# Decoder layers: delta-rule mixer, feed-forward, windowed attention, convolution and gated embedding

A Trainium2 kernel in raw Bass, and a series of changes to it. Each change is traced through the code, then its result is given.

The kernel runs a chain of layers over 256 tokens and 2048 features, held as 16 tiles of 128 partitions. SyncE streams weight units into a ring of four slots, TensorE multiplies them into PSUM banks 0 to 3, and ScalarE or VectorE evacuates each bank and raises `tile_free`. The mixer layer works in four chunks of 64 tokens: it builds masked pair matrices, inverts them by forward substitution on VectorE, and carries a state from chunk to chunk. Large buffers are placed at fixed SBUF offsets and shared by phases that follow one another. Every hand-over between engines is ordered by named counting semaphores, and VectorE orders its own dependent instructions through the `own` chain or by waiting on a count that it raised itself.

## The inputs

The reference program's inputs, by name, type and shape:

~~~text
x: float32 [1, 256, 2048]
c: float32 [1, 2048]
ada_w: float32 [2048, 12288]
ada_b: float32 [12288]
ada_table: float32 [1, 12288]
norm_mix_pre: float32 [1, 2048]
norm_mix_post: float32 [1, 2048]
norm_ffn_pre: float32 [1, 2048]
norm_ffn_post: float32 [1, 2048]
rwkv_mu: float32 [1, 6, 2048]
rwkv_w_rkv: float32 [1, 3, 2048, 2048]
rwkv_w0: float32 [1, 2048]
rwkv_w1: float32 [1, 2048, 96]
rwkv_w2: float32 [1, 96, 2048]
rwkv_a0: float32 [1, 2048]
rwkv_a1: float32 [1, 2048, 96]
rwkv_a2: float32 [1, 96, 2048]
rwkv_v0: float32 [0, 2048]
rwkv_v1: float32 [0, 2048, 64]
rwkv_v2: float32 [0, 64, 2048]
rwkv_g1: float32 [1, 2048, 256]
rwkv_g2: float32 [1, 256, 2048]
rwkv_k_k: float32 [1, 2048]
rwkv_k_a: float32 [1, 2048]
rwkv_r_k: float32 [1, 32, 64]
rwkv_ln_w: float32 [1, 2048]
rwkv_ln_b: float32 [1, 2048]
rwkv_w_o: float32 [1, 2048, 2048]
ssm_w_in: float32 [0, 2048, 10304]
ssm_conv_w: float32 [0, 4, 6144]
ssm_conv_b: float32 [0, 6144]
ssm_dt_bias: float32 [0, 64]
ssm_a_log: float32 [0, 64]
ssm_d: float32 [0, 64]
ssm_norm: float32 [0, 4096]
ssm_w_out: float32 [0, 4096, 2048]
ffn_w_in: float32 [1, 2048, 11008]
ffn_conv_w: float32 [1, 3, 11008]
ffn_conv_b: float32 [1, 11008]
ffn_w_out: float32 [1, 5504, 2048]
p_2: float32 [1, 1, 256, 256]
norm_gain_2: float32 [1, 2048]
w_in_2: float32 [1, 2048, 6656]
q_norm_gain_2: float32 [1, 64]
k_norm_gain_2: float32 [1, 64]
attn_sinks_2: float32 [1, 16]
conv_w_2: float32 [1, 3, 1024]
w_out_2: float32 [1, 2048, 2048]
ple_gate_norm_gain_2: float32 [1, 2048]
w_ple_gate_2: float32 [1, 2048, 2048]
b_ple_gate_2: float32 [1, 2048]
w_ple_proj_2: float32 [1, 256, 2048]
ple_norm_gain_2: float32 [1, 2048]
~~~

## The kernel

This version passes the check below. Parts that the changes do not touch are left out, as marked.

~~~python
from contextlib import ExitStack
import numpy as np
import concourse.bass as bass
from concourse import mybir
F32 = mybir.dt.float32
F32R = mybir.dt.float32r
ACT = mybir.ActivationFunctionType
ALU = mybir.AluOpType
AX_X = mybir.AxisListType.X
D = 2048
S = 256
P = 128
NT = D // P
TT = S // P
CH = 64
NCH = S // CH
HD = 64
NH = D // HD
LORA = 96
FF = 5504
FT = FF // P
RING = 4
BANKS = 4
E05 = float(np.exp(-0.5))
RMS_EPS, GN_EPS, NEG = 1e-6, 64e-5, -1e30
ROT, THETA, WINDOW = 16, 500000.0, 128
QH, KVH = 16, 4
PHASES = [("w1", 1, 1, 1, 0), ("w2", 1, NT, NT, 0), ("a1", 1, 1, 1, 0), ("a2", 1, NT, NT, 0), ("g1", 2, 2, 2, 0),
# ... lines 29 to 32 left out
UNIT, TILE, STEP, HALF = {}, {}, {}, {}
HALF_STEPS = []
# ... lines 35 to 39 left out
WB = 4
PARAM_COLS = [("ada_b", 96), ("ada_t", 96), ("n_mix_pre", NT), ("n_mix_post", NT), ("n_ffn_pre", NT),
# ... lines 42 to 45 left out
CONST_COLS = [("ident", P), ("gmask", P), ("smask", S), ("blk2", 2), ("cen", P), ("ones", 1),
              ("eps", 2), ("cos", S), ("sin", S), ("perm", P), ("amask", 3 * P)]
def columns(cols):
    at, n = {}, 0
    for name, w in cols:
        at[name] = (n, n + w)
        n += w
    return at, n
PCOL, NPARAM = columns(PARAM_COLS)
CCOL, NCONST = columns(CONST_COLS)
# ... lines 56 to 84 left out
    def __init__(self, eng, sem):
        self.eng, self.sem, self.n, self.it, self.per = eng, sem, 0, None, 0
    def add(self, ins):
        self.n += 1
        ins.then_inc(self.sem, 1)
    def __call__(self, ins):
        self.add(ins)
        self.sync()
    def sync(self):
        self.eng.wait_ge(self.sem, self.n if self.it is None else self.it * self.per + self.n)
    def loop(self, n, per):
        with self.eng.Fori(0, n) as it:
            self.it, self.per, start = it, per, self.n
            yield it
            assert self.n - start == per, (self.n - start, per)
        self.it, self.n = None, start + n * per
def build(nc, t, out, stage=99, dbg=None):
    with ExitStack() as ctx:
        def sb(name, shape):
            return ctx.enter_context(nc.sbuf_tensor(name, shape, F32))
        def sem(name):
            return ctx.enter_context(nc.semaphore(name))
        def param(name, i=None, n=1):
            a, b = PCOL[name]
            return prm[:, a:b] if i is None else prm[:, a + i:a + i + n]
        def param_at(name, off, i):
            return prm[:, bass.ds(PCOL[name][0] + off + i, 1)]
        def const(name):
            return cst[:, slice(*CCOL[name])]
# ... lines 114 to 130 left out
        pend = sb("pend", [P, NT, NCH])
        tmp = sb("tmp", [P, 1024])
        base = nc.sbuf_base
        def place(name, kib, shape, dt=F32):
            return nc.alloc_sbuf_tensor_at(name, shape, dt, offset=base + int(kib * 1024))
        mixb = place("mixb", 0, [P, NT, S])
        cum = place("cum", 16, [P, NT, S])
        bk_t = place("bk", 32, [P, 8192])
        ar_t = place("ar", 64, [P, 8192])
        zb = place("zb", 96, [P, 4096])
        cb = place("cb", 112, [P, D])
        h = place("h", 120, [P, NT, S])
        mixa = place("mixa", 136, [P, NT, S])
        xlo = place("xlo", 0, [P, NT, S], F32R)
        xhi = place("xhi", 16, [P, NT, S], F32R)
        whi = place("whi", 32, [P, WB, 1024], F32R)
        wlo = place("wlo", 48, [P, WB, 1024], F32R)
        yhi = place("yhi", 64, [P, NT, S], F32R)
        ylo = place("ylo", 80, [P, NT, S], F32R)
        hidhi = place("hidhi", 64, [P, FT, S], F32R)
# ... lines 151 to 163 left out
        ps = ctx.enter_context(nc.psum_tensor("ps", [P, 8, 512], F32))
# ... lines 165 to 170 left out
        sprd = sem("sprd")
        gate_e = sem("gate_e")
        ld_ada = [[sem(f"ld_ada{q}_{j}") for j in range(4)] for q in range(3)]
        landed = [sem(f"landed{j}") for j in range(RING)]
        pe_step = sem("pe_step")
        tile_free = sem("tile_free")
        ada_used = sem("ada_used")
        mod_rdy = sem("mod_rdy")
        silu_c = sem("silu_c")
        dve_own = sem("dve_own")
        mix_a = sem("mix_a")
        mix_b = sem("mix_b")
        h_rdy = sem("h_rdy")
        xn_rdy = sem("xn_rdy")
        rms_sq = [sem(f"rms_sq{k}") for k in range(7)]
        rms_sum = sem("rms_sum")
        rms_root = sem("rms_root")
        rms_rec = sem("rms_rec")
        rms_bc = sem("rms_bc")
        lora_act = sem("lora_act")
        cum_rdy = sem("cum_rdy")
        hs_sum = sem("hs_sum")
        hs_max = sem("hs_max")
        hs_root = sem("hs_root")
        hs_rec = sem("hs_rec")
        hs_bc = sem("hs_bc")
        hs_used = sem("hs_used")
        pw_rdy = sem("pw_rdy")
        kf_rdy = sem("kf_rdy")
        bk_rdy = sem("bk_rdy")
        gab_mm = sem("gab_mm")
        gab_rdy = sem("gab_rdy")
        gab_tr = sem("gab_tr")
        pair_rdy = sem("pair_rdy")
        inv_rdy = sem("inv_rdy")
        rexp = sem("rexp")
        ar_rdy = sem("ar_rdy")
        c_g, e_g = sem("c_g"), sem("e_g")
# ... lines 209 to 214 left out
        c_s, e_s = sem("c_s"), sem("e_s")
        bonp = sem("bonp")
        bon_sum = sem("bon_sum")
        bon_cp = sem("bon_cp")
        cen_mm = sem("cen_mm")
        cen_ev = sem("cen_ev")
        gn_bc = sem("gn_bc")
        gn_m1 = sem("gn_m1")
        gn_ln = sem("gn_ln")
        x_done = sem("x_done")
        cv_act = sem("cv_act")
        cv_silu = sem("cv_silu")
        hid_rdy = sem("hid_rdy")
        st_out = sem("st_out")
        w_hi = sem("w_hi")
        w_lo = sem("w_lo")
        y_hi = sem("y_hi")
        y_lo = sem("y_lo")
        x_hi = sem("x_hi")
        x_lo = sem("x_lo")
        x_spill = sem("x_spill")
        x_back = sem("x_back")
        cv_hi = sem("cv_hi")
        cz = sem("cz")
        at = {n: sem("at_" + n) for n in ("sum", "root", "rec", "bc", "nrm", "cp", "rot", "qk", "sc", "sce",
                                          "max", "exp", "es", "pr", "tr", "tre", "pv", "gs", "cc")}
        block = ctx.enter_context(nc.Block())
        bk_f, ar_f = bk_t[:], ar_t[:]
        bk = bk_f.rearrange("p (i c a t) -> p i c a t", i=NT, c=NCH, a=2)
        ar = ar_f.rearrange("p (i c a t) -> p i c a t", i=NT, c=NCH, a=2)
        bkv = bk_f.rearrange("p (n a t) -> p n a t", a=2, t=CH)
        arv = ar_f.rearrange("p (n a t) -> p n a t", a=2, t=CH)
        yc = h
        xr = mixa
        ada4 = bk_f.rearrange("p (s n) -> p s n", s=4)
        ada2 = zb[:].rearrange("p (s n) -> p s n", s=2)
        pt = sg
        gs = mixb[:].rearrange("p i s -> p (i s)").rearrange("p (n t) -> p n t", t=P)
        flat_h = h[:].rearrange("p i s -> p (i s)")
        bkt = flat_h[:, 0:2048].rearrange("p (i m) -> p i m", m=P)
        tt_ = flat_h[0:CH, 2048:4096].rearrange("p (n t) -> p n t", t=CH)
        flat_c = cum[:].rearrange("p i s -> p (i s)")
        rr = flat_c[0:CH, 0:2048]
        uv = flat_c[:, 2048:4096]
        pair = zb[:].rearrange("p (t s) -> p t s", s=CH)
        st = tmp[:].rearrange("p (i v) -> p i v", v=HD)
        gab = mixb[0:CH].rearrange("p i s -> p (i s)").rearrange("p (n t) -> p n t", t=CH // 2)
        gab4 = gab.rearrange("p (c i e) t -> p c i e t", c=NCH, e=2)
        gs4 = gs.rearrange("p (i e) t -> p i e t", e=2)
        def split64(a):
            return a.rearrange("p (c t) -> p c t", t=CH)
        def bk_tile(i, a):
            return bkv[:, bass.ds(i * NCH, NCH), a, :]
        def ar_tile(i, a):
            return arv[:, bass.ds(i * NCH, NCH), a, :]
        MIX = {"r": 0, "k": 1, "v": 2, "w": 3, "a": 4, "g": 5}
        MIX_BUF = {"w": mixa, "a": mixb, "g": mixa, "k": mixb, "r": mixa, "v": mixb}
        ADA_PARTS = [(0, 32, 4), (32, 64, 2), (64, 96, 2)]
        def ada_slot(part, j):
            return (ada4 if part == 0 else ada2)[:, j, :]
        @block.sync
        def _(sp):
            sp.dma_start(cb[:], t["c"]).then_inc(ld_c, 16)
            sp.dma_start(cst[:], t["const"]).then_inc(ld_par, 16)
            sp.dma_start(prm[:], t["param"]).then_inc(ld_par, 16)
            sp.dma_start(mixa[:].rearrange("p i s -> p (i s)"), t["x"]).then_inc(ld_x, 16)
            def load(u, src, width, it=None, parts=P):
                sp.dma_start(ring[0:parts, u % RING, 0:width], src).then_inc(landed[u % RING], 16)
            released = {}
            for name, nu, _, ns, split in PHASES:
# ... lines 285 to 287 left out
            def stream(name, src, n, split=True):
                b = UNIT[name]
                rounds = n // RING
                for k in range(RING):
                    sp.wait_ge(*released[b + k - RING])
                    load(b + k, src[k], 2048)
                if rounds > 1:
# ... lines 295 to 304 left out
            def few(name, srcs, parts=P):
                b = UNIT[name]
                for k, src in enumerate(srcs):
                    if b + k >= RING:
                        sp.wait_ge(*released[b + k - RING])
                    load(b + k, src, src.shape[1], parts=parts)
# ... lines 311 to 353 left out
        def _(pool):
            def ada(part):
                lo, hi, n = ADA_PARTS[part]
                def load(j, it):
                    src = t["ada"][lo + j] if it is None else \
                        t["ada"][bass.ds(it * n + (lo + j), 1)].rearrange("o p n -> (o p) n")
                    pool.dma_start(ada_slot(part, j), src).then_inc(ld_ada[part][j], 16)
# ... lines 361 to 369 left out
            for q in range(4):
                pool.wait_ge(rexp, q + 1)
                r4 = arv[:, 16 * q:16 * q + 16, 1, :]
                nc.gpsimd.tensor_tensor(r4, r4, px[:, :, 1:CH + 1], ALU.mult).then_inc(ar_rdy, 1)
            pool.wait_ge(c_tt, NCH)
            ada(2)
        @block.tensor
        def _(pe):
            mm = nc.tensor.matmul
            ident = const("ident")
            def rms(k, sq, phase=None):
                if phase:
                    pe.wait_ge(tile_free, TILE[phase] + NT)
# ... lines 383 to 393 left out
                m.then_inc(rms_bc, 1)
            def unit_in(u, it=None, rounds=1):
                v = 16 * (u // RING + 1)
                pe.wait_ge(landed[u % RING], v if it is None else it * (16 * rounds) + v)
            def bank_free(tile, it=None, per=BANKS):
                if tile >= BANKS:
                    pe.wait_ge(tile_free, tile + 1 - BANKS if it is None else it * per + (tile + 1 - BANKS))
            def k_tiles(w, act, bank, n=NT, m=P):
                for k in range(n):
                    last = mm(ps[0:m, bank, 0:S], w[:, k * m:(k + 1) * m], act[:, k, :],
                              start=k == 0, stop=k == n - 1)
                return last
            def project(name, act, n):
                u0, t0 = UNIT[name], TILE[name]
                def one(k, it):
                    unit_in(u0 + k, it)
                    bank_free(t0 + k, it)
                    k_tiles(ring[:, (u0 + k) % RING], act, (t0 + k) % BANKS).then_inc(pe_step, 1)
                with pe.Fori(0, n // 4) as it:
                    for k in range(4):
                        one(k, it)
                for k in range(n // 4 * 4, n):
                    one(k, None)
            def half_in(name, j, it=None, rounds=1):
                v = HALF[name] + j + 1
                pe.wait_ge(w_lo, v if it is None else it * (8 * rounds) + v)
                return (HALF[name] + j) % WB
            def split_tiles(slot, n, xh, xl, k0, bank, first, last):
                for k in range(n):
                    w_h, w_l = whi[:, slot, k * P:(k + 1) * P], wlo[:, slot, k * P:(k + 1) * P]
                    mm(ps[:, bank, 0:S], w_h, xh(k0 + k), start=first and k == 0, stop=False)
                    mm(ps[:, bank, 0:S], w_h, xl(k0 + k), start=False, stop=False)
                    m = mm(ps[:, bank, 0:S], w_l, xh(k0 + k), start=False, stop=last and k == n - 1)
                return m
            def tiles_of(a, b=None):
                return lambda k: a[:, k, :] if b is None or k < 8 else b[:, k - 8, :]
            def project_split(name, xh, xl, n):
                def one(k, it):
                    bank_free(TILE[name] + k, it)
                    for x in range(2):
                        slot = half_in(name, 2 * k + x, it)
                        split_tiles(slot, 8, xh, xl, 8 * x, (TILE[name] + k) % BANKS, x == 0, x == 1).then_inc(pe_step, 1)
                if n >= 8:
                    with pe.Fori(0, n // 4) as it:
# ... lines 438 to 441 left out
            def lora_out(name, width, kt, act, per_unit):
                for k in range(NT):
# ... lines 444 to 449 left out
                    for q in range(kt):
                        m = mm(ps[:, (TILE[name] + k) % BANKS, 0:S], w[:, q, o:o + P], act[q],
                               start=q == 0, stop=q == kt - 1)
                    m.then_inc(pe_step, 1)
            def head_sums(src, bank):
                for i in range(NT):
                    for tt in range(TT):
                        m = mm(ps[:, bank, tt * NH + 2 * i:tt * NH + 2 * i + 2], src(i, tt), const("blk2"),
                               start=True, stop=True)
                return m
            def head_spread(val, i, bank, col):
                for tt in range(TT):
                    m = spread_pair(val, tt * NH + 2 * i, bank, col + tt * P)
                return m
            def spread_pair(val, at_col, bank, col):
                for e in range(2):
                    m = mm(ps[e * HD:(e + 1) * HD, bank, col:col + P],
                           val[:, at_col + e:at_col + e + 1].to_broadcast([P, HD]), ident, start=True, stop=True)
                return m
            pe.wait_ge(ld_par, 32)
            rms(0, mixb)
            pe.wait_ge(mix_b, NT)
            unit_in(UNIT["w1"])
            k_tiles(ring[:, UNIT["w1"] % RING], mixa, TILE["w1"] % BANKS, m=LORA).then_inc(pe_step, 1)
            pe.wait_ge(lora_act, 1)
            lora_out("w2", LORA, 1, [uw[0:LORA, :]], NT)
            pe.wait_ge(mix_b, 2 * NT)
            unit_in(UNIT["a1"])
            bank_free(TILE["a1"])
            k_tiles(ring[:, UNIT["a1"] % RING], mixb, TILE["a1"] % BANKS, m=LORA).then_inc(pe_step, 1)
            pe.wait_ge(lora_act, 2)
            lora_out("a2", LORA, 1, [uw[0:LORA, :]], NT)
            pe.wait_ge(mix_b, 3 * NT)
            for k in range(2):
                unit_in(UNIT["g1"] + k)
                bank_free(TILE["g1"] + k)
                k_tiles(ring[:, (UNIT["g1"] + k) % RING], mixa, (TILE["g1"] + k) % BANKS).then_inc(pe_step, 1)
            pe.wait_ge(mix_b, 4 * NT)
            project("k", mixb, NT)
            pe.wait_ge(tile_free, TILE["r"])
            for i in range(NT):
                for c in range(NCH):
                    b, o = CH * (c % 2), (c // 2) * NH + 2 * i
                    m = mm(ps[b:b + CH, 4, o:o + 2], ar[:, i, c, 1, :], const("blk2"), start=True, stop=True)
            m.then_inc(hs_sum, 1)
            pe.wait_ge(hs_rec, 1)
            for q in range(8):
                if q >= 4:
                    pe.wait_ge(hs_used, q - 3)
                for e in range(2):
                    m = head_spread(rs, 2 * q + e, 4 + q % 4, e * S)
                m.then_inc(hs_bc, 1)
            HC = CH // 2
            pe.wait_ge(bk_rdy, 4)
            pe.wait_ge(hs_used, 8)
            for half in range(2):
                for g in range(8):
                    if g >= 4 or half:
                        if g < 4:
                            pe.wait_ge(pair_rdy, 4)
                        else:
                            pe.wait_ge(gab_rdy, 8 * half + g - 3)
                    for n in range(16):
                        c, i, b = g // 2, n, HD * (g % 2)
                        m = mm(ps[0:CH, 4 + g % 4, n * HC:(n + 1) * HC], bk[b:b + HD, i, c, 0, :],
                               ar[b:b + HD, i, c, 0, half * HC:(half + 1) * HC], start=True, stop=True)
                    m.then_inc(gab_mm, 1)
                pe.wait_ge(gab_rdy, 8 * half + 8)
                for g in range(4):
                    for n in range(8):
                        m = nc.tensor.transpose(ps[:, 4 + g, n * CH:(n + 1) * CH], gab[:, :, 8 * g + n],
                                                ident[0:CH, 0:CH])
                    m.then_inc(gab_tr, 1)
            pe.wait_ge(mix_b, 5 * NT)
            project("r", mixa, NT)
            pe.wait_ge(mix_b, 6 * NT)
            project("v", mixb, NT)
            pe.wait_ge(ar_rdy, 5)
            pe.wait_ge(tile_free, TILE["g2"])
            pe.wait_ge(inv_rdy, 1)
            for c in range(NCH):
                for g in range(8):
                    if c and g >= 4 and g < 6:
                        pe.wait_ge(e_y, c)
# ... lines 534 to 561 left out
                def r_at(hh):
                    n = hh % 2 * NT + hh // 2
                    return ps[0:CH, 4 + n // 8, (n % 8) * HD:(n % 8 + 1) * HD]
# ... lines 565 to 727 left out
        def _(act):
            A = nc.scalar.activation
            def at_tile(buf, i):
                return buf[:, bass.ds(i, 1), :].rearrange("p o s -> p (o s)")
            def bank(t):
                return ps[:, t % BANKS, 0:S]
            def squares(k, src, waits=None, base=0):
                for q in range(4):
                    if waits is not None:
                        act.wait_ge(waits, base + 4 * (q + 1))
                    A(mixb[:, 4 * q:4 * q + 4, :], src[:, 4 * q:4 * q + 4, :], ACT.Square).then_inc(rms_sq[k], 1)
            def root(k):
                act.wait_ge(rms_sum, k + 1)
                A(rt[:, 0:TT], ps[:, 7, 0:TT], ACT.Sqrt, scale=1.0 / D, bias=const("eps")[:, 0:1]).then_inc(rms_root, 1)
            def modulate(dst, r, piece, scale, bias):
                with act.Fori(0, 4) as it:
                    act.wait_ge(xn_rdy, it + (4 * piece + 1))
                    for k in range(4):
                        i = it * 4 + k
                        src = mixa if r == 0 else dst
                        b = bias(i) if bias else 0.0
                        A(at_tile(dst, i), at_tile(src, i), ACT.Identity, scale=scale(i), bias=b).then_inc(h_rdy, 1)
                act.wait_ge(h_rdy, NT * (r + 1))
            def mix(name):
                m = MIX[name]
                with act.Fori(0, NT) as it:
                    A(at_tile(MIX_BUF[name], it), at_tile(h, it), ACT.Identity,
                      scale=omu[:, bass.ds(it + m * NT, 1)]).then_inc(mix_a, 1)
            phase = {p[0]: p for p in PHASES}
            def hi_part(name, j, it=None, rounds=1):
                u = UNIT[name] + j
                v = 16 * (u // RING + 1)
                act.wait_ge(landed[u % RING], v if it is None else it * (16 * rounds) + v)
                n = 2048 if name != "fo" or j % 3 < 2 else (FT - 32) * P
                for x in range(2):
                    hf = HALF[name] + 2 * j + x
                    if hf >= WB:
                        v = STEP[name] + 2 * j + x - WB + 1
                        act.wait_ge(pe_step, HALF_STEPS[hf - WB] if it is None else it * (8 * rounds) + v)
                    m = min(1024, n - 1024 * x)
                    A(whi[:, hf % WB, 0:m], ring[:, u % RING, 1024 * x:1024 * x + m], ACT.Copy).then_inc(w_hi, 1)
            def evac(name, n, ops, after=None):
                _, nu, nt, ns, split = phase[name]
                s0, t0, q, per = STEP[name], TILE[name], ns // nt, nu // nt
                def one(k, it, last=False):
                    if split:
                        for j in range(per * k + 1, per * (k + 1) + 1):
                            if not (last and j == per * (k + 1)):
                                hi_part(name, j, it, per)
                            elif after:
                                hi_part(after, 0)
                    act.wait_ge(pe_step, s0 + q * (k + 1) if it is None else it * (4 * q) + (s0 + q * (k + 1)))
                    ops(k if it is None else it * 4 + k, bank(t0 + k)).then_inc(tile_free, 1)
                rounds = n // 4 - split
                if rounds > 1:
                    with act.Fori(0, rounds) as it:
                        for k in range(4):
                            one(k, it)
                else:
                    rounds = 0
                for k in range(rounds * 4, n):
                    one(k, None, k == n - 1)
            def split_x(k, src, wait, base):
                for q in range(4):
                    act.wait_ge(wait, base + 4 * (q + 1))
                    A(xhi[:, 4 * q:4 * q + 4, :], src[:, 4 * q:4 * q + 4, :], ACT.Copy).then_inc(x_hi, 1)
            act.wait_ge(ld_par, 32)
            act.wait_ge(ld_c, 16)
# ... lines 796 to 802 left out
            mix("a")
            act.wait_ge(pe_step, STEP["w1"] + 1)
            A(uw[0:LORA, :], ps[0:LORA, TILE["w1"] % BANKS, 0:S], ACT.Tanh).then_inc(lora_act, 1)
            act.wait_ge(lora_act, 1)
            act.sem_inc(tile_free, 1)
            evac("w2", NT, lambda i, b: A(at_tile(cum, i), b, ACT.Sigmoid, bias=param_at("w0", 0, i)))
            mix("g")
            act.wait_ge(pe_step, STEP["a1"] + 1)
            A(uw[0:LORA, :], ps[0:LORA, TILE["a1"] % BANKS, 0:S], ACT.Identity).then_inc(lora_act, 1)
            act.wait_ge(lora_act, 2)
            act.sem_inc(tile_free, 1)
            mix("k")
            evac("a2", NT, lambda i, b: A(bk_tile(i, 0), split64(b), ACT.Sigmoid, bias=param_at("a0", 0, i)))
            for k in range(2):
                act.wait_ge(pe_step, STEP["g1"] + k + 1)
                A(sg[:, k, :], bank(TILE["g1"] + k), ACT.Sigmoid).then_inc(tile_free, 1)
            mix("r")
            def key_ops(i, b):
                A(bk_tile(i, 1), split64(b), ACT.Copy)
                A(ar_tile(i, 0), split64(b), ACT.Identity, scale=param_at("k_k", 0, i))
                return A(ar_tile(i, 1), split64(b), ACT.Square, scale=param_at("k_k", 0, i))
            evac("k", NT, key_ops)
            act.wait_ge(hs_max, 1)
            A(rt[:], rt[:], ACT.Sqrt).then_inc(hs_root, 1)
            act.wait_ge(cum_rdy, NT)
            act.wait_ge(hs_sum, 1)
            for q in range(4):
                if q:
                    act.wait_ge(bk_rdy, q)
                c4 = flat_c[:, 1024 * q:1024 * (q + 1)]
                A(px[:, :, 1:CH + 1], split64(c4), ACT.Exp, scale=-E05)
                A(tmp[:], c4, ACT.Exp, scale=E05).then_inc(pw_rdy, 1)
                act.wait_ge(pw_rdy, q + 1)
                A(pend[:, 4 * q:4 * q + 4, :].rearrange("p i c -> p (i c)"), px[:, :, CH], ACT.Copy)
                for k in range(4):
                    i = 4 * q + k
                    last = A(ar[:, i, :, 1, :], bk[:, i, :, 0, :], ACT.Identity, scale=param("k_a", i), bias=oka[:, i:i + 1])
                last.then_inc(kf_rdy, 1)
            for half in range(2):
                for g in range(4):
                    act.wait_ge(gab_tr, 4 * half + g + 1)
                    A(pair[:, 32 * half + 8 * g:32 * half + 8 * g + 8, :].rearrange("p t s -> p (t s)"),
                      ps[:, 4 + g, :], ACT.Copy).then_inc(pair_rdy, 1)
            mix("v")
            act.wait_ge(bk_rdy, 4)
            with act.Fori(0, 4) as it:
                for k in range(4):
                    act.wait_ge(pe_step, it * 4 + (STEP["r"] + k + 1))
                    A(ar_tile(it * 4 + k, 1), split64(bank(TILE["r"] + k)), ACT.Copy).then_inc(tile_free, 1)
                act.wait_ge(ar_rdy, it + 1)
                A(px[:, :, 1:CH + 1], split64(flat_c[:, bass.ds(it * 1024, 1024)]), ACT.Exp, scale=-E05).then_inc(rexp, 1)
            evac("v", NT, lambda i, b: A(at_tile(mixa, i), b, ACT.Copy))
            act.wait_ge(ar_rdy, 5)
            for c in range(NCH):
                act.wait_ge(c_v, c + 1)
                A(uv[CH:P, :], ps[0:CH, 0:4, :].rearrange("p b n -> p (b n)"), ACT.Copy).then_inc(e_v, 1)
                act.wait_ge(c_bk, c + 1)
                A(bkt.rearrange("p i m -> p (i m)"), ps[:, 4:8, :].rearrange("p b n -> p (b n)"), ACT.Copy).then_inc(e_bk, 1)
                act.wait_ge(c_r, 2 * c + 1)
                A(rr, ps[0:CH, 4:8, :].rearrange("p b n -> p (b n)"), ACT.Copy).then_inc(e_r, 1)
                act.wait_ge(c_y, c + 1)
                A(ar[:, :, c, 0, :], ps[:, 4:6, :].rearrange("p b n -> p (b n)").rearrange("p (i t) -> p i t", t=CH),
                  ACT.Copy).then_inc(e_y, 1)
            act.wait_ge(bonp, 1)
            for q in range(8):
                act.wait_ge(cen_mm, q + 1)
                A(yc[:, 2 * q:2 * q + 2, :].rearrange("p i s -> p (i s)"), ps[:, q % 4, :], ACT.Copy)
                A(mixb[:, 2 * q:2 * q + 2, :].rearrange("p i s -> p (i s)"), ps[:, q % 4, :], ACT.Square).then_inc(cen_ev, 1)
            act.wait_ge(hs_sum, 2)
            A(rt[:], ps[:, 6, 0:64], ACT.Sqrt, scale=1.0 / HD, bias=const("eps")[:, 1:2]).then_inc(hs_root, 1)
            for q in range(8):
                act.wait_ge(gn_m1, 2 * q + 2)
                for e in range(2):
                    i = 2 * q + e
                    A(yc[:, i, :], yc[:, i, :], ACT.Identity, scale=param("ln_w", i), bias=param("ln_b", i)).then_inc(gn_ln, 1)
            def raw_and_square(dst, sq=mixb):
                def ops(i, b):
                    A(at_tile(dst, i), b, ACT.Copy)
                    return A(at_tile(sq, i), b, ACT.Square)
                return ops
            act.wait_ge(tile_free, TILE["wo"])
            act.dma_start(mixa[:].rearrange("p i s -> p (i s)"), t["x"]).then_inc(ld_x, 16)
            for q in range(4):
                act.wait_ge(tile_free, TILE["g2"] + 4 * (q + 1))
                A(yhi[:, 4 * q:4 * q + 4, :], yc[:, 4 * q:4 * q + 4, :], ACT.Copy).then_inc(y_hi, 1)
            hi_part("wo", 0)
            evac("wo", NT, raw_and_square(cum), "fi")
# ... lines 890 to 926 left out
            def k_ops(i, b):
                A(qk[:, i, :], b, ACT.Identity, scale=param("kg"))
                return A(qsq[:, i, :], b, ACT.Square)
# ... lines 930 to 936 left out
            def q_ops(i, b):
                A(at_tile(qk, i + 2), b, ACT.Identity, scale=param("qg"))
                return A(at_tile(qsq, i + 2), b, ACT.Square)
# ... lines 940 to 953 left out
            def conv_tile(i, it):
                def reach(sem, per, v):
                    act.wait_ge(sem, i * per + v)
                def split(k):
                    if k < 4 or it is not None:
                        hi_part("zc", k if it is not None else 4 * i + k, it)
                    else:
                        hi_part("zo", 0)
                split(1)
                reach(pe_step, 8, s0 + 2)
                reach(at["cc"], 1, 1)
                A(tmp[:, 0:S], bank(t0), ACT.Copy).then_inc(tile_free, 1)
                split(2)
                reach(at["cp"], 1, 1)
                A(tmp[:, S:2 * S], tmp[:, 2 * S:3 * S], ACT.Identity, scale=param_at("cw", 16, i)).then_inc(cv_act, 1)
                split(3)
                split(4)
                reach(pe_step, 8, s0 + 8)
                reach(tile_free, 4, t0 + 3)
                A(tmp[:, 3 * S:4 * S], bank(t0 + 3), ACT.Silu).then_inc(tile_free, 1)
                reach(cz, 1, 1)
                A(at_tile(cvhi, i), tmp[:, 0:S], ACT.Copy).then_inc(cv_hi, 1)
            with act.Fori(0, 7) as it:
                conv_tile(it, it)
            conv_tile(7, None)
            for n in range(QH):
                act.wait_ge(at["tr"], n + 1)
                if n >= 2:
                    act.wait_ge(at["pv"], n - 1)
                A(ptr[:, n % 2, :], ps[:, 4 + n % 2, 0:3 * P], ACT.Copy).then_inc(at["tre"], 1)
            s0 = STEP["zo"]
            for k in range(NT):
                if k < NT - 1:
                    hi_part("zo", k + 1)
                else:
                    hi_part("pg", 0)
            squares(5, xr, tile_free, TILE["zo"])
            evac("pe", NT, raw_and_square(ee, esq))
            root(5)
            modulate(h, 3, 3, lambda i: param_at("n_gate", 0, i), None)
            split_x(5, h, h_rdy, 3 * NT)
            root(6)
            with act.Fori(0, 4) as it:
                act.wait_ge(e_rdy, it + 1)
                for k in range(4):
                    A(at_tile(ee, it * 4 + k), at_tile(ee, it * 4 + k), ACT.Identity,
                      scale=param_at("n_ple", 0, it * 4 + k)).then_inc(e_fin, 1)
            s0, t0 = STEP["pg"], TILE["pg"]
            def gate_tile(k, it, last=False):
                if not last:
                    hi_part("pg", k + 1, it)
                act.wait_ge(pe_step, s0 + 2 * k + 2 if it is None else it * 8 + (s0 + 2 * k + 2))
                v = 2 * NT + k - 3
                act.wait_ge(x_done, v if it is None else it * 4 + v)
                A(tmp[:, (k % 4) * S:(k % 4 + 1) * S], bank(t0 + k), ACT.Sigmoid,
                  bias=param_at("b_gate", 0, k if it is None else it * 4 + k)).then_inc(tile_free, 1)
            with act.Fori(0, 3) as it:
                for k in range(4):
# ... lines 1012 to 1015 left out
        def _(dve):
            V = nc.vector
            own = Chain(dve, dve_own)
            def at_tile(buf, i):
                return buf[:, bass.ds(i, 1), :].rearrange("p o s -> p (o s)")
            def ada(part):
                lo, hi, n = ADA_PARTS[part]
                for it in own.loop((hi - lo) // n, 1):
                    for j in range(n):
                        dve.wait_ge(ld_ada[part][j], it * 16 + 16)
                        w = ada_slot(part, j)
                        V.tensor_tensor_reduce(out=w, in0=w, in1=cb[:], scale=1.0, scalar=0.0, op0=ALU.mult,
                                               op1=ALU.add, accum_out=sums[:, j:j + 1]).then_inc(ada_used, 1)
                    dve.wait_ge(ada_used, it * n + (lo + n))
                    own(V.tensor_copy(mod[:, bass.ds(it * n + lo, n)], sums[:, 0:n]))
                own(V.tensor_tensor(mod[:, lo:hi], mod[:, lo:hi], prm[:, lo:hi], ALU.add))
            def mix(name, n):
                m, buf = MIX[name], MIX_BUF[name]
                with dve.Fori(0, NT) as it:
                    dve.wait_ge(mix_a, it + (n * NT + 1))
                    d = at_tile(buf, it)[:, 1:S]
                    V.scalar_tensor_tensor(d, at_tile(h, it)[:, 0:S - 1], param_at("mu", m * NT, it), d,
                                           ALU.mult, ALU.add).then_inc(mix_b, 1)
# ... lines 1039 to 1056 left out
            def lo_x(k, src, sem_hi, hi, lo, sem_lo):
                for q in range(4):
                    dve.wait_ge(sem_hi, 4 * k + q + 1)
                    V.tensor_tensor(lo[:, 4 * q:4 * q + 4, :], src[:, 4 * q:4 * q + 4, :],
                                    hi[:, 4 * q:4 * q + 4, :].bitcast(F32), ALU.subtract).then_inc(sem_lo, 1)
            def rec(k):
                dve.wait_ge(rms_root, k + 1)
                V.reciprocal(rs[:, 0:TT], rt[:, 0:TT]).then_inc(rms_rec, 1)
            def spread(k, dst, src, sem, base=0):
                dve.wait_ge(rms_bc, k + 1)
                for q in range(4):
                    V.tensor_tensor(dst[:, 4 * q:4 * q + 4, :], src[:, 4 * q:4 * q + 4, :],
                                    ps[:, 7, S:2 * S].unsqueeze(1).to_broadcast([P, 4, S]), ALU.mult).then_inc(sem, 1)
            def residual(k, gate, gain):
                own(V.tensor_tensor(sc1[:], gate, gain, ALU.mult))
# ... lines 1072 to 1086 left out
            ada(0)
            V.scalar_tensor_tensor(sc1[:], mod[:, NT:2 * NT], 1.0, param("n_mix_pre"), ALU.add, ALU.mult).then_inc(mod_rdy, 1)
            spread(0, mixa, mixa, xn_rdy)
            mix("w", 0)
# ... lines 1091 to 1093 left out
                V.tensor_tensor_scan(at_tile(cum, it), const("smask"), at_tile(cum, it), 0.0, ALU.mult, ALU.add).then_inc(cum_rdy, 1)
            mix("g", 2)
            mix("k", 3)
            mix("r", 4)
            ada(1)
            dve.wait_ge(hs_sum, 1)
            V.tensor_scalar(rt[:], ps[:, 4, 0:64], 1e-24, None, ALU.max).then_inc(hs_max, 1)
            dve.wait_ge(hs_root, 1)
            V.reciprocal(rs[:], rt[:]).then_inc(hs_rec, 1)
            for q in range(4):
                n = slice(16 * q, 16 * q + 16)
                for e in range(2):
                    b = 2 * q + e
                    dve.wait_ge(hs_bc, b + 1)
                    d = arv[:, 8 * b:8 * b + 8, 0, :]
                    V.tensor_tensor(d, d, split64(ps[:, 4 + b % 4, :]), ALU.mult).then_inc(hs_used, 1)
                dve.wait_ge(hs_used, 2 * q + 2)
                dve.wait_ge(kf_rdy, q + 1)
                own.add(V.tensor_tensor(bkv[:, n, 1, :], bkv[:, n, 1, :], arv[:, n, 1, :], ALU.mult))
                own(V.tensor_tensor(bkv[:, n, 0, :], bkv[:, n, 0, :], arv[:, n, 0, :], ALU.mult))
                own.add(V.scalar_tensor_tensor(arv[:, n, 0, :], arv[:, n, 0, :], -1.0, px[:, :, 0:CH], ALU.mult, ALU.mult))
                own.add(V.tensor_tensor(bkv[:, n, 1, :], bkv[:, n, 1, :], split64(tmp[:]), ALU.mult))
                V.tensor_tensor(bkv[:, n, 0, :], bkv[:, n, 0, :], split64(tmp[:]), ALU.mult).then_inc(bk_rdy, 1)
            HC = CH // 2
            for half in range(2):
                mask = const("gmask")[0:CH, half * HC:(half + 1) * HC].unsqueeze(1).to_broadcast([CH, 16, HC])
                if half:
                    dve.wait_ge(gab_tr, 4)
                for g in range(8):
                    dve.wait_ge(gab_mm, 8 * half + g + 1)
                    V.tensor_tensor(gab4[:, g // 2, :, g % 2, :], ps[0:CH, 4 + g % 4, :].rearrange("p (n t) -> p n t", t=HC),
                                    mask, ALU.mult).then_inc(gab_rdy, 1)
            mix("v", 5)
            dve.wait_ge(pair_rdy, 8)
            own(V.memset(zb[:, 0:4096:CH + 1], 1.0))
            wide = ps[:, 4:8, :].rearrange("p b n -> p (b n)")
            for r in range(1, CH):
                cuts = [(0, r, wide)] if r < 16 else [(0, r // 2, wide), (r // 2, r, tmp[:])]
                for lo, hi, room in cuts:
                    o = room[:, 0:(hi - lo) * (r - lo)].rearrange("p (j s) -> p j s", s=r - lo)
                    own.add(V.tensor_tensor(o, pair[:, lo:r, lo:hi].rearrange("p s j -> p j s"),
                                            pair[:, r, lo:r].unsqueeze(1).to_broadcast([P, hi - lo, r - lo]), ALU.mult))
                own.sync()
                for lo, hi, room in cuts:
                    o = room[:, 0:(hi - lo) * (r - lo)].rearrange("p (j s) -> p j s", s=r - lo)
                    own.add(V.tensor_reduce(pair[:, r, lo:hi], o, AX_X, ALU.add))
                own.sync()
            dve.sem_inc(inv_rdy, 1)
            for c in range(NCH):
                for g in range(8):
                    dve.wait_ge(c_g, 8 * c + g + 1)
                    V.tensor_tensor(gs4[:, g // 2 * 4:g // 2 * 4 + 4, g % 2, :], ps[:, g, :].rearrange("p (n t) -> p n t", t=P),
                                    const("gmask").unsqueeze(1).to_broadcast([P, 4, P]), ALU.mult).then_inc(e_g, 1)
                dve.wait_ge(c_tt, c + 1)
                V.tensor_copy(tt_.rearrange("p n t -> p t n"),
                              ps[0:CH, 0:4, :].rearrange("p b n -> p (b n)").rearrange("p (t n) -> p t n", n=NH)).then_inc(e_tt, 1)
                dve.wait_ge(c_u, c + 1)
# ... lines 1151 to 1153 left out
                if c:
                    own(V.tensor_tensor(st, s_new, st, ALU.add))
                    s_new = st
                V.tensor_tensor(st, s_new, pend[:, :, c:c + 1].to_broadcast([P, NT, HD]), ALU.mult).then_inc(e_s, 1)
                dve.wait_ge(e_s, c + 1)
            for it in own.loop(NT, 1):
# ... lines 1160 to 1167 left out
            def y_end(q):
                dve.wait_ge(gn_ln, 2 * q + 2)
                yq = yc[:, 2 * q:2 * q + 2, :]
                own(V.tensor_tensor(yq, yq, mixa[:, 2 * q:2 * q + 2, :], ALU.add))
                for e in range(2):
                    i = 2 * q + e
                    dve.wait_ge(pe_step, STEP["g2"] + i + 1)
                    V.tensor_tensor(yc[:, i, :], yc[:, i, :], ps[:, (TILE["g2"] + i) % BANKS, 0:S], ALU.mult).then_inc(tile_free, 1)
            for q in range(8):
                dve.wait_ge(gn_bc, q + 1)
# ... lines 1178 to 1285 left out
                def reach(sem, per, v):
                    dve.wait_ge(sem, i * per + v)
                def split(k):
                    if k < 4 or it is not None:
                        lo_part("zc", k if it is not None else 4 * i + k, it)
                    else:
                        lo_part("zo", 0)
# ... lines 1293 to 1354 left out
_LAID = ["c", "const", "param", "x", "ada", "w1", "w2", "a1", "a2", "g1", "wk", "wr", "wv", "g2", "wo", "fi", "fo",
         "zin", "wp", "p", "zo", "pg"]
def lay_out(a):
    f = {k: np.asarray(v) for k, v in a.items()}
    def units(w):
        k, m = w.shape
        return np.ascontiguousarray(w.reshape(k // P, P, m // P, P).transpose(2, 1, 0, 3)).reshape(m // P, P, -1)
    def rows(w):
        k, m = w.shape
        return np.ascontiguousarray(w.reshape(k // P, P, m).transpose(1, 0, 2)).reshape(P, -1)
    def halves(w):
        return np.ascontiguousarray(w.reshape(2, P, 2, D // 2).transpose(2, 1, 0, 3)).reshape(2, P, -1)
    def vec(v):
        return np.asarray(v).reshape(-1, P).T
    out = {"c": np.tile(f["c"].reshape(1, D), (P, 1)), "const": constants()}
# ... lines 1370 to 1374 left out
    par = {
# ... lines 1376 to 1381 left out
        "n2": vec(f["norm_gain_2"][0]), "qg": np.tile(f["q_norm_gain_2"][0], 2)[:, None],
        "kg": np.tile(f["k_norm_gain_2"][0], 2)[:, None],
        "sink": np.tile(f["attn_sinks_2"][0][heads][None, :], (P, 1)), "cw": vec(f["conv_w_2"][0].reshape(-1)),
# ... lines 1385 to 1406 left out
def kernel(**inputs):
# ... lines 1408 to 1411 left out
    t = {n: nc.dram_tensor(f"in_{n}", laid[n].shape, F32, kind="ExternalInput").ap() for n in _LAID}
    out = nc.dram_tensor("out_0", (P, NT * S), F32, kind="ExternalOutput").ap()
    t["spill"] = nc.dram_tensor("spill", (P, NT * S), F32, kind="Internal").ap()
# ... lines 1415 to 1419 left out
~~~

## The check

Each version is built for the chip and then run in the instruction-level simulator with its race detector on. The run must end, and the outputs must be finite and agree with the reference within bounds. A version can fail by a data race (a PSUM bank conflict among them), a semaphore race, a deadlock, NaN or inf, wrong values, a read of memory that it has not written, or a refusal by the build. The simulator fills memory that was never written with NaN and refuses most reads of bytes that still belong to an earlier tile.

## Change 1, to the kernel above

This one passes the check and is taken as given; a later change starts from it.

~~~diff
--- before.py
+++ after.py
@@ -826,6 +826,10 @@
             A(rt[:], rt[:], ACT.Sqrt).then_inc(hs_root, 1)
             act.wait_ge(cum_rdy, NT)
             act.wait_ge(hs_sum, 1)
+            def r_tile(k, it=None):
+                act.wait_ge(pe_step, STEP["r"] + k + 1 if it is None else it * 4 + (STEP["r"] + k + 1))
+                i = k if it is None else it * 4 + k
+                A(ar_tile(i, 1), split64(bank(TILE["r"] + k)), ACT.Copy).then_inc(tile_free, 1)
             for q in range(4):
                 if q:
                     act.wait_ge(bk_rdy, q)
~~~

## Change 2, on top of change 1

~~~diff
--- before.py
+++ after.py
@@ -403,17 +403,17 @@
                     last = mm(ps[0:m, bank, 0:S], w[:, k * m:(k + 1) * m], act[:, k, :],
                               start=k == 0, stop=k == n - 1)
                 return last
-            def project(name, act, n):
+            def project(name, act, n, first=0):
                 u0, t0 = UNIT[name], TILE[name]
                 def one(k, it):
                     unit_in(u0 + k, it)
                     bank_free(t0 + k, it)
                     k_tiles(ring[:, (u0 + k) % RING], act, (t0 + k) % BANKS).then_inc(pe_step, 1)
-                with pe.Fori(0, n // 4) as it:
+                for k in range(first, -(-first // 4) * 4):
+                    one(k, None)
+                with pe.Fori(-(-first // 4), n // 4) as it:
                     for k in range(4):
                         one(k, it)
-                for k in range(n // 4 * 4, n):
-                    one(k, None)
             def half_in(name, j, it=None, rounds=1):
                 v = HALF[name] + j + 1
                 pe.wait_ge(w_lo, v if it is None else it * (8 * rounds) + v)
@@ -492,6 +492,10 @@
                     b, o = CH * (c % 2), (c // 2) * NH + 2 * i
                     m = mm(ps[b:b + CH, 4, o:o + 2], ar[:, i, c, 1, :], const("blk2"), start=True, stop=True)
             m.then_inc(hs_sum, 1)
+            pe.wait_ge(mix_b, 5 * NT)
+            unit_in(UNIT["r"])
+            bank_free(TILE["r"])
+            k_tiles(ring[:, UNIT["r"] % RING], mixa, TILE["r"] % BANKS).then_inc(pe_step, 1)
             pe.wait_ge(hs_rec, 1)
             for q in range(8):
                 if q >= 4:
@@ -499,6 +503,7 @@
                 for e in range(2):
                     m = head_spread(rs, 2 * q + e, 4 + q % 4, e * S)
                 m.then_inc(hs_bc, 1)
+            project("r", mixa, NT // 2, 1)
             HC = CH // 2
             pe.wait_ge(bk_rdy, 4)
             pe.wait_ge(hs_used, 8)
@@ -520,8 +525,7 @@
                         m = nc.tensor.transpose(ps[:, 4 + g, n * CH:(n + 1) * CH], gab[:, :, 8 * g + n],
                                                 ident[0:CH, 0:CH])
                     m.then_inc(gab_tr, 1)
-            pe.wait_ge(mix_b, 5 * NT)
-            project("r", mixa, NT)
+            project("r", mixa, NT, NT // 2)
             pe.wait_ge(mix_b, 6 * NT)
             project("v", mixb, NT)
             pe.wait_ge(ar_rdy, 5)
@@ -840,21 +844,22 @@
                 A(pend[:, 4 * q:4 * q + 4, :].rearrange("p i c -> p (i c)"), px[:, :, CH], ACT.Copy)
                 for k in range(4):
                     i = 4 * q + k
-                    last = A(ar[:, i, :, 1, :], bk[:, i, :, 0, :], ACT.Identity, scale=param("k_a", i), bias=oka[:, i:i + 1])
+                    last = A(split64(mixb[:, i, :]), bk[:, i, :, 0, :], ACT.Identity, scale=param("k_a", i), bias=oka[:, i:i + 1])
                 last.then_inc(kf_rdy, 1)
+                for k in range(2 * q, 2 * q + 2):
+                    r_tile(k)
             for half in range(2):
                 for g in range(4):
                     act.wait_ge(gab_tr, 4 * half + g + 1)
                     A(pair[:, 32 * half + 8 * g:32 * half + 8 * g + 8, :].rearrange("p t s -> p (t s)"),
                       ps[:, 4 + g, :], ACT.Copy).then_inc(pair_rdy, 1)
             mix("v")
-            act.wait_ge(bk_rdy, 4)
-            with act.Fori(0, 4) as it:
+            with act.Fori(2, 4) as it:
                 for k in range(4):
-                    act.wait_ge(pe_step, it * 4 + (STEP["r"] + k + 1))
-                    A(ar_tile(it * 4 + k, 1), split64(bank(TILE["r"] + k)), ACT.Copy).then_inc(tile_free, 1)
-                act.wait_ge(ar_rdy, it + 1)
-                A(px[:, :, 1:CH + 1], split64(flat_c[:, bass.ds(it * 1024, 1024)]), ACT.Exp, scale=-E05).then_inc(rexp, 1)
+                    r_tile(k, it)
+            for q in range(4):
+                act.wait_ge(ar_rdy, q + 1)
+                A(px[:, :, 1:CH + 1], split64(flat_c[:, 1024 * q:1024 * (q + 1)]), ACT.Exp, scale=-E05).then_inc(rexp, 1)
             evac("v", NT, lambda i, b: A(at_tile(mixa, i), b, ACT.Copy))
             act.wait_ge(ar_rdy, 5)
             for c in range(NCH):
@@ -1104,16 +1109,16 @@
             V.tensor_scalar(rt[:], ps[:, 4, 0:64], 1e-24, None, ALU.max).then_inc(hs_max, 1)
             dve.wait_ge(hs_root, 1)
             V.reciprocal(rs[:], rt[:]).then_inc(hs_rec, 1)
+            for b in range(8):
+                dve.wait_ge(hs_bc, b + 1)
+                d = arv[:, 8 * b:8 * b + 8, 0, :]
+                V.tensor_tensor(d, d, split64(ps[:, 4 + b % 4, :]), ALU.mult).then_inc(hs_used, 1)
+            dve.wait_ge(hs_used, 8)
             for q in range(4):
                 n = slice(16 * q, 16 * q + 16)
-                for e in range(2):
-                    b = 2 * q + e
-                    dve.wait_ge(hs_bc, b + 1)
-                    d = arv[:, 8 * b:8 * b + 8, 0, :]
-                    V.tensor_tensor(d, d, split64(ps[:, 4 + b % 4, :]), ALU.mult).then_inc(hs_used, 1)
-                dve.wait_ge(hs_used, 2 * q + 2)
                 dve.wait_ge(kf_rdy, q + 1)
-                own.add(V.tensor_tensor(bkv[:, n, 1, :], bkv[:, n, 1, :], arv[:, n, 1, :], ALU.mult))
+                kf = split64(mixb[:, 4 * q:4 * q + 4, :].rearrange("p i s -> p (i s)"))
+                own.add(V.tensor_tensor(bkv[:, n, 1, :], bkv[:, n, 1, :], kf, ALU.mult))
                 own(V.tensor_tensor(bkv[:, n, 0, :], bkv[:, n, 0, :], arv[:, n, 0, :], ALU.mult))
                 own.add(V.scalar_tensor_tensor(arv[:, n, 0, :], arv[:, n, 0, :], -1.0, px[:, :, 0:CH], ALU.mult, ALU.mult))
                 own.add(V.tensor_tensor(bkv[:, n, 1, :], bkv[:, n, 1, :], split64(tmp[:]), ALU.mult))
~~~

The change runs half of the "r" projection before the pair products, moves the key factor from `ar` to `mixb`, and hoists the `hs_bc` loop. Two things are to be checked: whether every other use of `mixb` is ordered against the key factor's writes and reads, and whether the waits on `pe_step`, `tile_free` and `bk_rdy` can all be met in the new order.

`project("k", mixb, NT)` reads the old `mixb`, and a later matmul raises `hs_sum`. The Trainium skill's page "TensorE: Matmul & The Clock Gate" has matmuls complete in program order, so `act.wait_ge(hs_sum, 1)` puts those reads before the key-factor writes. VectorE reads block `q` after `kf_rdy` reaches `q + 1`, and the next `own(...)` waits that read out. Its `gab` writes into `mixb` follow, and `mix("v")` follows `gab_tr` 8. Every use of `mixb` is ordered.

TensorE issues r tile 0, then eight spreads whose `hs_used` waits need only `hs_bc`. Tiles 1 to 3 need `tile_free` at most `TILE["r"]`, already awaited before `hs_sum`; tiles 4 to 7 need r tiles 0 to 3 copied. ScalarE raises `kf_rdy` to `q + 1` before `r_tile` in round `q`, so `bk_rdy` at `q + 1` needs no copy of that round. The copies fill slot 1 of `ar`, last read by the `hs_sum` matmuls. The dropped `act.wait_ge(bk_rdy, 4)` is covered by the waits on `gab_tr`, which TensorE raises after its own wait for `bk_rdy` 4, so VectorE's reads of `px` are over before the later `ACT.Exp` rewrites it. Eight copies plus eight in `act.Fori(2, 4)` give 16 increments for 16 tiles, and all waits are met.

Verdict: it passes the check.

Result: the version passed the check.

## Change 3, on top of change 2

~~~diff
--- before.py
+++ after.py
@@ -137,7 +137,7 @@
         cum = place("cum", 16, [P, NT, S])
         bk_t = place("bk", 32, [P, 8192])
         ar_t = place("ar", 64, [P, 8192])
-        zb = place("zb", 96, [P, 4096])
+        zb = place("zb", 96, [P, (CH + 1) * CH])
         cb = place("cb", 112, [P, D])
         h = place("h", 120, [P, NT, S])
         mixa = place("mixa", 136, [P, NT, S])
@@ -247,7 +247,7 @@
         yc = h
         xr = mixa
         ada4 = bk_f.rearrange("p (s n) -> p s n", s=4)
-        ada2 = zb[:].rearrange("p (s n) -> p s n", s=2)
+        ada2 = zb[:, 0:4096].rearrange("p (s n) -> p s n", s=2)
         pt = sg
         gs = mixb[:].rearrange("p i s -> p (i s)").rearrange("p (n t) -> p n t", t=P)
         flat_h = h[:].rearrange("p i s -> p (i s)")
@@ -256,7 +256,8 @@
         flat_c = cum[:].rearrange("p i s -> p (i s)")
         rr = flat_c[0:CH, 0:2048]
         uv = flat_c[:, 2048:4096]
-        pair = zb[:].rearrange("p (t s) -> p t s", s=CH)
+        pair = zb[:, 0:4096].rearrange("p (t s) -> p t s", s=CH)
+        pair_2 = zb[:].rearrange("p (b m) -> p b m", b=2)
         st = tmp[:].rearrange("p (i v) -> p i v", v=HD)
         gab = mixb[0:CH].rearrange("p i s -> p (i s)").rearrange("p (n t) -> p n t", t=CH // 2)
         gab4 = gab.rearrange("p (c i e) t -> p c i e t", c=NCH, e=2)
@@ -1136,17 +1137,37 @@
             dve.wait_ge(pair_rdy, 8)
             own(V.memset(zb[:, 0:4096:CH + 1], 1.0))
             wide = ps[:, 4:8, :].rearrange("p b n -> p (b n)")
-            for r in range(1, CH):
+            ta = pair_2[:, :, 0:HC * CH].rearrange("p b (t s) -> p b t s", s=CH)
+            for r in range(1, HC):
                 cuts = [(0, r, wide)] if r < 16 else [(0, r // 2, wide), (r // 2, r, tmp[:])]
-                for lo, hi, room in cuts:
-                    o = room[:, 0:(hi - lo) * (r - lo)].rearrange("p (j s) -> p j s", s=r - lo)
-                    own.add(V.tensor_tensor(o, pair[:, lo:r, lo:hi].rearrange("p s j -> p j s"),
-                                            pair[:, r, lo:r].unsqueeze(1).to_broadcast([P, hi - lo, r - lo]), ALU.mult))
+                rooms = [room[:, 0:2 * (hi - lo) * (r - lo)].rearrange("p (b j s) -> p b j s", b=2, s=r - lo)
+                         for lo, hi, room in cuts]
+                for (lo, hi, _), o in zip(cuts, rooms):
+                    own.add(V.tensor_tensor(o, ta[:, :, lo:r, lo:hi].rearrange("p b s j -> p b j s"),
+                                            ta[:, :, r, lo:r].unsqueeze(2).to_broadcast([P, 2, hi - lo, r - lo]),
+                                            ALU.mult))
                 own.sync()
-                for lo, hi, room in cuts:
-                    o = room[:, 0:(hi - lo) * (r - lo)].rearrange("p (j s) -> p j s", s=r - lo)
-                    own.add(V.tensor_reduce(pair[:, r, lo:hi], o, AX_X, ALU.add))
+                for (lo, hi, _), o in zip(cuts, rooms):
+                    own.add(V.tensor_reduce(ta[:, :, r, lo:hi], o, AX_X, ALU.add))
                 own.sync()
+            def product(dst, left, right, rows, cols, ks):
+                n, m, k = rows[1] - rows[0], cols[1] - cols[0], ks[1] - ks[0]
+                o = wide[:, 0:n * m * k].rearrange("p (t s k) -> p t s k", t=n, k=k)
+                own(V.tensor_tensor(o, left[:, slice(*rows), slice(*ks)].unsqueeze(2).to_broadcast([P, n, m, k]),
+                                    right[:, slice(*ks), slice(*cols)].rearrange("p k s -> p s k").unsqueeze(1)
+                                    .to_broadcast([P, n, m, k]), ALU.mult))
+                own(V.tensor_reduce(dst[:, slice(*rows), slice(*cols)], o, AX_X, ALU.add))
+            t1, z = pair[:, 0:HC, 0:HC], pair[:, 0:HC, HC:CH]
+            a21, t2 = pair[:, HC:CH, 0:HC], pair[:, HC:CH, HC:CH]
+            for g in range(0, HC, 8):
+                step = min(HC, 2048 // (8 * (HC - g)) // 8 * 8)
+                for a in range(0, HC, step):
+                    product(z, a21, t1, (a, a + step), (g, g + 8), (g, HC))
+            for g in range(8, HC + 8, 8):
+                step = min(HC, 2048 // (8 * g) // 8 * 8)
+                for a in range(0, HC, step):
+                    product(a21, t2, z, (g - 8, g), (a, a + step), (0, g))
+            own(V.memset(z, 0.0))
             dve.sem_inc(inv_rdy, 1)
             for c in range(NCH):
                 for g in range(8):
~~~

The change widens `zb` by 64 columns and inverts each pair matrix as two diagonal blocks joined by `product`. Two things are to be checked: whether the accesses made through the wider `zb` leave the contents of `cb` intact for later readers, and whether `product` reads only finished values of `t1`, `t2`, `a21` and `z`.

`zb` now spans 4160 fp32 columns, 16,640 bytes from 96 KiB, so its last 64 columns are the first 64 of `cb` at 112 KiB. `pair_2` has halves of 2080 columns, and 2080 is row 32, column 32 of `pair`. The loop stops at `r = 31` and touches columns below `r`, so its highest element is 2080 + 31 * 64 + 30 = 4094. The diagonal `memset` ends at 4095, and `ada2` and `pair` are cut at 4096. No printed access through `zb` reaches `cb`.

With `t1` and `t2` the inverted blocks, the lower left block is `t2` times `a21` times `t1`. The first loop reads `a21` and `t1` and writes `z`; the second reads `t2` and `z` and writes `a21`, so neither overwrites an operand it still needs. Each room in `wide` is at most 2048 elements, which is its size, and each room in `tmp` is at most 512 of its 1024. The Trainium skill's page "VectorE: DVE Perf Modes" asks for a semaphore on a same-engine read-after-write; `own(...)` and `own.sync()` supply it after every step. `z` is zeroed before `inv_rdy`.

Verdict: it passes the check.

Result: the version passed the check.

## Change 4, to the kernel above

~~~diff
--- before.py
+++ after.py
@@ -1100,16 +1100,16 @@
             V.tensor_scalar(rt[:], ps[:, 4, 0:64], 1e-24, None, ALU.max).then_inc(hs_max, 1)
             dve.wait_ge(hs_root, 1)
             V.reciprocal(rs[:], rt[:]).then_inc(hs_rec, 1)
+            for b in range(8):
+                dve.wait_ge(hs_bc, b + 1)
+                d = arv[:, 8 * b:8 * b + 8, 0, :]
+                V.tensor_tensor(d, d, split64(ps[:, 4 + b % 4, :]), ALU.mult).then_inc(hs_used, 1)
+            dve.wait_ge(hs_used, 8)
             for q in range(4):
                 n = slice(16 * q, 16 * q + 16)
-                for e in range(2):
-                    b = 2 * q + e
-                    dve.wait_ge(hs_bc, b + 1)
-                    d = arv[:, 8 * b:8 * b + 8, 0, :]
-                    V.tensor_tensor(d, d, split64(ps[:, 4 + b % 4, :]), ALU.mult).then_inc(hs_used, 1)
-                dve.wait_ge(hs_used, 2 * q + 2)
                 dve.wait_ge(kf_rdy, q + 1)
-                own.add(V.tensor_tensor(bkv[:, n, 1, :], bkv[:, n, 1, :], arv[:, n, 1, :], ALU.mult))
+                kf = split64(mixb[:, 4 * q:4 * q + 4, :].rearrange("p i s -> p (i s)"))
+                own.add(V.tensor_tensor(bkv[:, n, 1, :], bkv[:, n, 1, :], kf, ALU.mult))
                 own(V.tensor_tensor(bkv[:, n, 0, :], bkv[:, n, 0, :], arv[:, n, 0, :], ALU.mult))
                 own.add(V.scalar_tensor_tensor(arv[:, n, 0, :], arv[:, n, 0, :], -1.0, px[:, :, 0:CH], ALU.mult, ALU.mult))
                 own.add(V.tensor_tensor(bkv[:, n, 1, :], bkv[:, n, 1, :], split64(tmp[:]), ALU.mult))
~~~

The change gathers VectorE's eight `hs_bc` multiplies into one loop ahead of the key loop and takes the key factor `kf` from `mixb` instead of `arv`. Two things are to be checked: whether TensorE's waits on `hs_used` can be met with the gathered loop, and whether `mixb` holds the key factor for block `q` once `kf_rdy` reaches `q + 1`.

TensorE's spread loop waits on `hs_used, q - 3` for `q` from 4 to 7, that is for 1 to 4, and later on `hs_used, 8`. The gathered loop waits only on `hs_bc, b + 1` and raises `hs_used` once per `b`, eight times in all. The first four spreads need no `hs_used`, and each multiply on bank `4 + b % 4` frees the spread four later. These waits are met.

ScalarE still writes the key factor with `last = A(ar[:, i, :, 1, :], bk[:, i, :, 0, :], ACT.Identity`, and the fourth such write of each block raises `kf_rdy`. That count therefore vouches for slot 1 of `ar`. `mixb` was filled by `mix("k")`, since `MIX_BUF` maps "k" to `mixb`; `mix("r")` goes to `mixa`, and `evac("k", NT, key_ops)` writes only `bk` and `ar`. So `kf` is the mixed input of the key projection. VectorE multiplies `bkv[:, n, 1, :]` by it while the factor in `ar` goes unread. The data are written and finite, so nothing stops the kernel, but every key is scaled wrongly and the outputs are wrong.

Verdict: it gives wrong values.

Result: the version gave wrong values.

~~~text
output 0 (1, 256, 2048): relative error 7.978e-01 (under 2e-2 is asked for); farthest at (0, 140, 498): 863.219482421875 for -230.29261779785156
~~~
